# A change to a kernel

A Trainium2 kernel in raw Bass. Each change is traced through the code before it is run; then its result is given, and at the end why.

## The inputs

From the reference program:

~~~python
D_MODEL = 1024
BATCH = 1
SEQ = 256
DEPTH = 4
N_MIXERS = 3
N_A = (DEPTH + 2) // 3
N_B = (DEPTH + 1) // 3
N_C = DEPTH // 3
BLOCK = 128
N_META = 16
PAD = BLOCK - N_META
NEG = -1e30
DEEPNORM_ALPHA = (2.0 * DEPTH) ** 0.25
DEEPNORM_BETA = (8.0 * DEPTH) ** -0.25
LN_EPS = 1e-5
RMS_EPS = 1e-6
FOX_HEADS = 16
FOX_HEAD_DIM = 64
FOX_GATE_BIAS = 4.0
SWA_Q_HEADS = 16
SWA_KV_HEADS = 2
SWA_HEAD_DIM = 64
WINDOW = 128
ROPE_THETA = 500000.0
ROPE_DIM = SWA_HEAD_DIM // 4
MLA_HEADS = 16
MLA_Q_LORA = 384
MLA_KV_LORA = 256
MLA_NOPE = 64
MLA_ROPE = 32
MLA_V = 64
MLA_ROPE_THETA = 10000.0
D_FF = 2816
CONV_W = 3
kernel_name = "hybrid_fox_swa_mla_convffn_trunk"
~~~

The reference program's inputs, by name, type and shape:

~~~text
x: float32 [1, 256, 1024]
meta_tokens: float32 [16, 1024]
ln1_g: float32 [4, 1024]
ln1_b: float32 [4, 1024]
ln2_g: float32 [4, 1024]
ln2_b: float32 [4, 1024]
fox_w_in: float32 [2, 1024, 3088]
fox_b_f: float32 [2, 16]
fox_w_o: float32 [2, 1024, 1024]
swa_w_in: float32 [1, 1024, 1280]
swa_sinks: float32 [1, 16]
swa_w_o: float32 [1, 1024, 1024]
mla_w_a: float32 [1, 1024, 672]
mla_g_q: float32 [1, 384]
mla_g_kv: float32 [1, 256]
mla_w_uq: float32 [1, 384, 1536]
mla_w_ukv: float32 [1, 256, 2048]
mla_w_o: float32 [1, 1024, 1024]
ffn_w_in: float32 [4, 1024, 5632]
ffn_conv_w: float32 [4, 3, 5632]
ffn_conv_b: float32 [4, 5632]
ffn_w_out: float32 [4, 2816, 1024]
~~~

## The kernel

This version passes the check below. Parts that the changes do not touch are left out, as marked.

~~~python
from contextlib import ExitStack
import numpy as np
import concourse.bass as bass
from concourse import mybir
F32 = mybir.dt.float32
F32R = mybir.dt.float32r
ALU = mybir.AluOpType
ACT = mybir.ActivationFunctionType
P = 128
D = 1024
DC = D // P
SEQ = 256
N_META = 16
T = SEQ + N_META
DEPTH = 4
ALPHA = (2.0 * DEPTH) ** 0.25
# ... lines 17 to 20 left out
HD = 64
ROPE_DIM = HD // 4
WINDOW = 128
Q_LORA, KV_LORA, MLA_ROPE = 384, 256, 32
D_FF = 2816
FC = D_FF // P
FA = 13
SPLIT = (FA + 1) // 2
# ... lines 29 to 35 stand in the diff
X_PARTS = 2
ROW = 288
PAIRS = HEADS // 2
ROPED0 = 1 + PAIRS + 1
CHUNKS = ((0, N_META), (N_META, N_META + P), (N_META + P, T))
SCOL = (0, 16, 160, 432)
SW = SCOL[3]
PCOL = (0, P, 3 * P)
# ... lines 44 to 46 left out
KINDS = tuple(("fox", "swa", "mla")[i % 3] for i in range(DEPTH))
K_ROWS = {"fox": HD + 1, "swa": HD, "mla": HD + MLA_ROPE}
SCALE = {"fox": HD ** -0.5, "swa": HD ** -0.5, "mla": (HD + MLA_ROPE) ** -0.5}
class Stage:
    def __init__(self, name, panels, units, body=None, banks=BANKS, shift=0):
        self.name, self.panels, self.units, self.banks, self.shift = name, panels, units, banks, shift
        self.body = body or len(panels)
        self.turns = len(panels) // self.body
        self.body_units = units // max(1, self.turns)
    def new_units(self, j):
        before = {u for p in self.panels[:j] for u, _, _ in p}
        return sorted({u for u, _, _ in self.panels[j]} - before)
def whole(name, n, body=None, banks=BANKS, shift=0):
# ... lines 60 to 70 left out
def down(name):
    one = [(u, t, sum(DOWN_TILES[:u]) + t) for u in range(3) for t in range(DOWN_TILES[u])]
    return Stage(name, [[(3 * j + u, t, k) for u, t, k in one] for j in range(DC)], 3 * DC, 4)
MIXER = {
    "fox": [whole("v", 8, 4), whole("qk", 16, banks=2), whole("o", 8, 4)],
    "swa": [whole("vk", 2), whole("q", 8, banks=2), whole("o", 8, 4, shift=2)],
    "mla": [whole("a", 6), rope_head("r"), Stage("vt", [], 2, body=1), latent_pairs("qk"), whole("o", 8, 4)],
}
FFN = [whole("up", 2 * FC, 4), down("down")]
def plan():
    u = p = 0
    layers = []
    for kind in KINDS:
        stages = {}
        for s in MIXER[kind] + FFN:
            stages[s.name] = (s, u, p)
            u += s.units
            p += len(s.panels)
        layers.append(stages)
    return layers, u, p
LAYERS, N_UNITS, _ = plan()
# ... lines 92 to 98 stand in the diff
    for name, width in (
        ("ident", P), ("ones", P), ("perm_swa", P), ("perm_mla", P),
        ("mask_causal", SW), ("mask_window", SW),
        ("cos_swa", T), ("sin_swa", T), ("cos_mla", T), ("sin_mla", T),
        ("ln", DEPTH * 2 * 2 * DC), ("conv", DEPTH * 2 * FC * 4), ("sinks", HEADS),
# ... lines 104 to 108 left out
CONST, N_CONST = const_columns()
INITS = 8
def build_program(nc, x, weights, consts, out):
    with ExitStack() as ctx:
        def sb(name, shape, dt=F32):
            return ctx.enter_context(nc.sbuf_tensor(name, shape, dt))
        def sem(name):
            return ctx.enter_context(nc.semaphore(name))
        h_all = sb("h", [P, DC + 2, T])
        h, squares = h_all[:, 0:DC], h_all[:, DC:DC + 2]
# ... lines 119 to 122 left out
        with nc.sbuf_tensor("keys", [P, HEADS, T], F32) as keys:
# ... lines 124 to 128 left out
        raw = [sb(f"raw{s}", [P, UNIT]) for s in range(RING)]
        w_hi = [sb(f"w_hi{s}", [P, UNIT], F32R) for s in range(RING)]
        w_lo = [sb(f"w_lo{s}", [P, UNIT], F32R) for s in range(RING)]
# ... lines 132 to 145 left out
        totals = sb("totals", [P, 2, T])
        rstd = sb("rstd", [P, T])
        eps = sb("eps", [P, 4])
        lat_col = sb("lat_col", [P, 2, 3])
        q_scale = sb("q_scale", [P, 3])
        ps = ctx.enter_context(nc.psum_tensor("ps", [P, 8, 512], F32))
# ... lines 152 to 155 left out
        ident, ones = c("ident"), c("ones")
        ln_par = c("ln").rearrange("p (n two k) -> p n two k", two=2, k=DC)
        conv_par = c("conv").rearrange("p (l j w) -> p l j w", l=DEPTH, w=4)
        gate_parts = [g[:].rearrange("p (n k m) -> p n k m", n=2, k=DC) for g in (gate_hi, gate_lo)]
        x_view = x.rearrange("k p t -> p k t")
        raw_landed = [sem(f"raw_landed{s}") for s in range(RING)]
        x_landed = [sem(f"x_landed{n}") for n in range(X_PARTS)]
        const_landed, out_stored = sem("const_landed"), sem("out_stored")
        hi_ready, lo_ready, w_used = sem("hi_ready"), sem("lo_ready"), sem("w_used")
        panel_done, bank_free = sem("panel_done"), sem("bank_free")
# ... lines 166 to 172 stand in the diff
        exped, normed, transposed = sem("exped"), sem("normed"), sem("transposed")
        pt_copied, mixed = sem("pt_copied"), sem("mixed")
        o_hi, o_split = sem("o_hi"), sem("o_split")
        v_turned, v_copied = sem("v_turned"), sem("v_copied")
        gate_hi_done, gate_split = sem("gate_hi_done"), sem("gate_split")
# ... lines 178 to 185 stand in the diff
        dve_own, act_own, pool_own = sem("dve_own"), sem("act_own"), sem("pool_own")
        class Own:
            def __init__(self, eng, s):
                self.eng, self.s, self.base, self.k = eng, s, 0, 0
# ... lines 190 to 195 left out
            def turned(self, turns):
                assert self.k == self.per, (self.k, self.per)
                self.base += turns * self.per
                self.k, self.looping = 0, False
            def link(self, ins):
                ins.then_inc(self.s, 1)
                self.k += 1
                value = self.i * self.per + (self.off + self.k) if self.looping else self.base + self.k
                self.eng.wait_ge(self.s, value)
        def bank(p, n=BANKS):
            return ps[:, p % n, 0:T]
        def at(buf, i):
            return buf[:, i, :] if isinstance(i, int) else \
# ... lines 209 to 214 stand in the diff
                return at((hid_hi, hid_lo)[part], k)
            return at(hid2[:, part], k - FA)
        def turns(eng, n, emit, first=0):
            if n - first == 1:
# ... lines 219 to 224 left out
        def _(sp):
            sp.dma_start(raw[0][:], weights[0]).then_inc(raw_landed[0], 16)
# ... lines 227 to 229 left out
            for u in range(1, RING):
                sp.dma_start(raw[u][:], weights[u]).then_inc(raw_landed[u], 16)
            sp.dma_start(cst[:], consts).then_inc(const_landed, 16)
            def unit(u, s):
                sp.wait_ge(lo_ready, u - (RING - 1))
                src = weights[u] if isinstance(u, int) else weights[bass.ds(u, 1)].rearrange("a p n -> p (a n)")
                sp.dma_start(raw[s][:], src).then_inc(raw_landed[s], 16)
            full = N_UNITS // RING
            with sp.Fori(1, full) as i:
                for s in range(RING):
                    unit(i * RING + s, s)
            for u in range(full * RING, N_UNITS):
                unit(u, u % RING)
            for chunk in range(DC):
                sp.wait_ge(out_ready, chunk + 1)
                sp.dma_start(out[chunk], h[:, chunk, N_META:T]).then_inc(out_stored, 16)
# ... lines 246 to 252 stand in the diff
                    pe.wait_ge(bank_free, freed)
                elif not (isinstance(pn, int) and pn < s.banks):
                    pe.wait_ge(bank_free, pn - (s.banks - 1))
                tiles = s.panels[j]
                new = set(s.new_units(j))
                for n, (u, t, k) in enumerate(tiles):
                    if n < k0:
                        continue
                    un = i * s.body_units + (u0 + u)
                    first = u in new
                    if first:
                        pe.wait_ge(lo_ready, un + 1)
# ... lines 265 to 270 stand in the diff
                    m = pe.matmul(b, whi, xhi, start=n == 0, stop=False)
                    if first and not (isinstance(un, int) and un == 0):
                        m.then_inc(w_used, 1)
                    pe.matmul(b, whi, xlo, start=False, stop=False)
                    m = pe.matmul(b, wlo, xhi, start=False, stop=n == len(tiles) - 1)
                m.then_inc(panel_done, 1)
            def leading_panels(s, u0, p0, rhs, ready, count, t0, ks=range(DC)):
                for k in ks:
                    ready(k)
                    for j in range(count):
                        b, slot = bank(p0 + j + s.shift)[:, t0:T], (u0 + j) % RING
                        if k == 0:
                            if p0 + j >= BANKS:
                                pe.wait_ge(bank_free, p0 if s.shift else p0 + j - (BANKS - 1))
                            pe.wait_ge(lo_ready, u0 + j + 1)
# ... lines 286 to 294 left out
            def leading_from_h(n, s, u0, p0, count, t0):
                slots = [(u0 + j) % RING for j in range(count)]
                banks = [bank(p0 + j + s.shift)[:, t0:T] for j in range(count)]
                for k in range(DC - 1):
                    at_k = slice(k * P, (k + 1) * P)
                    pe.wait_ge(norm_hi, 8 * n + k + 1)
                    for j, (b, slot) in enumerate(zip(banks, slots)):
                        if k == 0:
                            if p0 + j >= BANKS:
                                pe.wait_ge(bank_free, p0 if s.shift else p0 + j - (BANKS - 1))
                            pe.wait_ge(lo_ready, u0 + j + 1)
                        m = pe.matmul(b, w_hi[slot][:, at_k], h_hi[:, k, t0:T], start=k == 0, stop=False)
                        if k == 0 and j == 0 and u0:
                            m.then_inc(w_used, 1)
                        pe.matmul(b, w_lo[slot][:, at_k], h_hi[:, k, t0:T], start=False, stop=False)
                    pe.wait_ge(h_ready, 8 * n + k + 1)
                    for b, slot in zip(banks, slots):
                        pe.matmul(b, w_hi[slot][:, at_k], h_lo[:, k, t0:T], start=False, stop=False)
                at_k = slice((DC - 1) * P, DC * P)
                pe.wait_ge(h_ready, 8 * n + DC)
                for j, (b, slot) in enumerate(zip(banks, slots)):
                    m = pe.matmul(b, w_hi[slot][:, at_k], h_hi[:, DC - 1, t0:T], start=False, stop=False)
                    if j:
                        m.then_inc(w_used, 1)
# ... lines 319 to 325 stand in the diff
                    for j in range(s.body):
                        if isinstance(i, int) and i == 0 and j < lead:
                            if j == 0 and name in ("o", "down"):
                                leading_panels(s, u0, p0, rhs, ready, lead, t0, range(led, DC))
# ... lines 330 to 336 stand in the diff
                    for i in range(s.turns):
                        turn(i)
                elif lead:
                    turn(0)
                    turns(pe, s.turns, turn, first=1)
                else:
                    turns(pe, s.turns, turn)
# ... lines 344 to 369 left out
            def score_pair(a, kind, m):
# ... lines 371 to 378 left out
                for ch, (lo, hi) in enumerate(CHUNKS):
                    hi_q = max(hi, P)
                    for s in range(2):
                        r = HD * s
                        ins = pe.matmul(ps[0:hi_q - lo, 2 + s, SCOL[ch]:SCOL[ch + 1]],
                                        queries[r:r + HD, m, lo:hi_q], keys[r:r + HD, m if fox else m // 4, 0:hi],
                                        start=not fox, stop=not fox or ch == 2)
                ins.then_inc(scored, 2)
            def turn(a, hn):
# ... lines 388 to 399 left out
                one(N_META, 1, 0)
                one(N_META + P, 2, 0)
                one(PT1 + TAIL, 2, P).then_inc(transposed, 1)
            def mix(a, kind, m):
                pe.wait_ge(pt_copied, HEADS * a + 2 * m + 2)
                pe.wait_ge(o_split, PAIRS * a + m)
                for n, (t, lo, c0) in enumerate(((0, 0, 0), (1, P, PT1), (2, 2 * P, PT2))):
                    for s in range(2):
                        hn = 2 * m + s
                        col = (hn // 8 if kind == "swa" else hn) * HD
                        ins = pe.matmul(ps[HD * s:HD * s + HD, 6, lo:T], v_tok[:, t, col:col + HD],
                                        probs_t[:, s, c0:c0 + T - lo], start=n == 0, stop=n == 2)
# ... lines 412 to 421 stand in the diff
                pe.matmul(ps[:, 6, 0:T], ones, squares[:, 1, :], start=False, stop=True).then_inc(sq_mean_done, 1)
                if n < 2 * DEPTH - 1:
                    slot = LAYERS[(n + 1) // 2][NEXT[n]][1] % RING
                    pe.wait_ge(hi_ready, LAYERS[(n + 1) // 2][NEXT[n]][1] + 1)
                    with pe.Fori(0, WARM // 4):
                        for _ in range(4):
                            pe.matmul(ps[:, 7, 0:T], w_hi[slot][:, 0:P], w_hi[slot][:, P:P + T], start=True, stop=True)
            def third_panel(a, ks):
                s, u0, p0 = LAYERS[a]["o"]
                t0 = LAST_FROM["o"] if a == DEPTH - 1 else 0
                b, slot = bank(p0 + O_LEAD + s.shift)[:, t0:T], (u0 + O_LEAD) % RING
                pe.wait_ge(masked, HEADS * (a + 1))
                pe.wait_ge(lo_ready, u0 + O_LEAD + 1)
                for k in ks:
                    whi, wlo = (w[slot][:, k * P:(k + 1) * P] for w in (w_hi, w_lo))
# ... lines 437 to 440 left out
            def o_ready(a, kind, k):
                if k == 0:
                    pe.wait_ge(bank_free, LAYERS[a]["o"][2])
# ... lines 444 to 452 left out
            def lead_o(a, kind, ks):
                s, u0, p0 = LAYERS[a]["o"]
                t0 = LAST_FROM["o"] if a == DEPTH - 1 else 0
# ... lines 456 to 458 left out
            for a, kind in enumerate(KINDS):
# ... lines 460 to 515 left out
                elif kind == "swa":
# ... lines 517 to 521 left out
                    def swap(src, done, where=7):
# ... lines 523 to 525 left out
                        pe.matmul(ps[:, where, 0:T], perm, src, start=True, stop=True).then_inc(swapped, 1)
# ... lines 527 to 551 left out
                else:
# ... lines 553 to 555 left out
                    _, uv, _ = LAYERS[a]["vt"]
                    sq, uq, pq = LAYERS[a]["qk"]
                    def sum_squares(ks):
                        is_q = ks[0] == 0
                        for k in ks:
                            pe.wait_ge(lat_sq, k + 1)
                            if not is_q:
                                pe.matmul(ps[:, 6, 0:T], ones, y[:, k % 4, :], start=k == ks[0], stop=k == ks[-1])
                        cols = ((0, P), (N_META, N_META + P), (N_META + P, T)) if is_q else \
                            ((0, P), (P, 2 * P), (2 * P, T))
                        for n, (lo, hi) in enumerate(cols):
                            for k in ks:
                                ins = pe.matmul(ps[0:hi - lo, 5 if is_q else 4, n:n + 1], y[:, k % 4, lo:hi],
                                                ones[:, 0:1], start=k == ks[0], stop=k == ks[-1])
                        ins.then_inc(lat_sum, len(ks))
                    def swap(src):
                        pe.wait_ge(roped, n_swap[0])
                        pe.matmul(ps[:, 7, 0:T], perm, src, start=True, stop=True).then_inc(swapped, 1)
# ... lines 574 to 582 left out
                    def value_panel(n):
# ... lines 584 to 588 left out
                        for k in range(KT):
                            slot = (uv + k) % RING
                            if n == 0:
                                pe.wait_ge(lo_ready, uv + k + 1)
# ... lines 593 to 649 left out
                output(2 * a + 1, "down", from_hidden, lambda k: pe.wait_ge(hid_ready, FC * a + k + 1))
        @block.scalar
        def _(act):
            own = Own(act, act_own)
            def split_hi(u):
                u, slot, rounds = u
                act.wait_ge(raw_landed[slot], rounds * 16)
                if not (isinstance(u, int) and u < RING):
                    act.wait_ge(w_used, u - (RING - 1))
                act.activation(w_hi[slot][:], raw[slot][:], ACT.Copy).then_inc(hi_ready, 1)
            def units_of(layer, name, i, j):
                s, u0, _ = LAYERS[layer][name]
                for u in s.new_units(j):
                    first = u0 + u + AHEAD
                    if isinstance(i, int) and i * s.body_units + first >= N_UNITS:
                        continue
# ... lines 666 to 678 stand in the diff
                    for i in range(s.turns):
                        turn(i)
                else:
                    turns(act, s.turns, turn)
                own.turned(s.turns)
            n_v = [0]
            def copy_value(m, where):
                act.wait_ge(v_turned, n_v[0] + m + 1)
                b = ps[:, where]
# ... lines 688 to 690 left out
            def exps(a, kind, hn):
# ... lines 692 to 695 left out
                if kind == "swa":
                    a0, _ = CONST["sinks"]
                    act.activation(sink_exp[:, s, :], stats[:, s, 0, :], ACT.Exp, bias=cst[:, a0 + hn:a0 + hn + 1])
                for ch, (lo, hi) in enumerate(CHUNKS):
                    r = hi - lo
                    ins = act.activation(probs[0:r, hn % 4, PCOL[ch]:PCOL[ch] + hi],
# ... lines 702 to 704 left out
                ins.then_inc(exped, 1)
# ... lines 706 to 713 left out
            def out_hi(a, m):
                act.wait_ge(mixed, PAIRS * a + m + 1)
                act.activation(hid_hi[:, m, :], ps[:, 6, 0:T], ACT.Copy).then_inc(o_hi, 1)
            def split_panel(a, name, j):
                for u in units_of(a, name, 0, j):
                    split_hi(u)
            def square(n, k):
                p0 = LAYERS[n // 2]["down" if n % 2 else "o"][2]
                act.wait_ge(bank_free, p0 + k + 1)
                if k >= 2:
                    act.wait_ge(sums_added, 6 * n + max(1, k - 2))
                elif n and k == 1:
                    act.wait_ge(sq_mean_done, n)
                act.activation(squares[:, k % 2, :], h[:, k, :], ACT.Square).then_inc(squared, 1)
# ... lines 728 to 737 stand in the diff
                act.activation(mean, ps[:, 5, 0:T], ACT.Copy).then_inc(mean_copied, 1)
                act.wait_ge(var_done, n + 1)
                own.link(act.activation(rstd[:], rstd[:], ACT.Ln, bias=eps[:, 0:1]))
                act.activation(rstd[:], rstd[:], ACT.Exp, scale=-0.5).then_inc(std_done, 1)
                last = n == 2 * DEPTH - 1
                for k in range(DC):
                    act.wait_ge(rescaled, 8 * n + k + 1)
                    beta = ln_par[:, n, 1, k:k + 1]
                    if last:
                        act.activation(h[:, k, :], h[:, k, :], ACT.Identity, bias=beta).then_inc(out_ready, 1)
                    else:
                        act.activation(h_hi[:, k, :], h[:, k, :], ACT.Identity, bias=beta).then_inc(norm_hi, 1)
            def affine(n, ks):
                for k in ks:
# ... lines 752 to 757 stand in the diff
                    act.wait_ge(x_landed[k * X_PARTS // DC], 16)
                act.activation(h_hi[:, k, :], h[:, k, :], ACT.Copy).then_inc(norm_hi, 1)
            for u in range(1, AHEAD):
                split_hi((u, u, 1))
            n_fox = 0
            for a, kind in enumerate(KINDS):
                if kind == "fox":
                    pq = LAYERS[a]["qk"][2]
                    def gate_act_ops():
# ... lines 767 to 775 left out
                        act.activation(lnu, u1, ACT.Ln).then_inc(gate_act, 1)
# ... lines 777 to 788 left out
                    def take_q(m):
                        act.wait_ge(panel_done, pq + 2 * m + 1)
                        act.activation(queries[:, m, :], bank(pq + 2 * m, 2), ACT.Copy,
                                       scale=SCALE["fox"]).then_inc(taken, 1)
# ... lines 793 to 838 left out
                else:
                    pa = LAYERS[a]["a"][2]
                    g0 = CONST["rms_g"][0]
                    def open_latent(k):
                        act.wait_ge(panel_done, pa + k + 1)
                        if k >= 4:
                            act.wait_ge(lat_sum, k - 3)
# ... lines 846 to 855 stand in the diff
                            open_latent(j)
                        if j < 4:
# ... lines 858 to 867 stand in the diff
                    _, uv, _ = LAYERS[a]["vt"]
                    sq, _, pq = LAYERS[a]["qk"]
                    def take_r(r):
                        p = pr + r
# ... lines 872 to 875 left out
                        act.activation(y[:, 2 + r % 2, :], bank(p, 2), ACT.Copy).then_inc(bank_free, 1)
                    def copy_vt(n):
                        chunk, half = n // 2, n % 2
# ... lines 879 to 885 stand in the diff
                        p = pq + 2 + 2 * m
                        act.wait_ge(panel_done, p + 1)
                        for s in range(2):
                            ins = act.activation(queries[0:HD, 2 * m + s, :], bank(p, 2)[HD * s:HD * s + HD], ACT.Copy)
                        ins.then_inc(q_taken, 1)
                    for r in range(2):
                        take_r(r)
                    split_unit(ur + AHEAD)
                    for n in range(6):
                        copy_vt(n)
                        if n == 0:
                            split_unit(uv + AHEAD)
                    split_unit(uv + 1 + AHEAD)
# ... lines 899 to 927 left out
                def silu(k, slot):
                    act.wait_ge(bank_free, k * 2 + (pu + 1 - 2 * FC * a))
                    act.activation(y[:, 2 * slot, :], y[:, 2 * slot, :], ACT.Silu).then_inc(silu_done, 1)
                def hidden_hi(k, dst):
                    act.wait_ge(gate_mul, k + 1)
                    act.activation(dst, gated[:], ACT.Copy).then_inc(hid_hi_done, 1)
                def up_turn(least):
                    def turn(i):
                        for j in range(4):
# ... lines 937 to 951 left out
                            act.activation(y[:, j, :], bank(pu + j), ACT.Identity,
                                           scale=col(2), bias=col(3)).then_inc(conv_begun, 1)
                    return turn
                turns(act, 1, up_turn(0))
                turns(act, SPLIT, up_turn(2), first=1)
                turns(act, FC // 2, up_turn(2 * SPLIT), first=SPLIT)
                silu(FC * a + FC - 1, 1)
                hidden_hi(FC * a + FC - 1, hidden(0, FC - 1))
                output(2 * a + 1, "down")
        @block.gpsimd
        def _(pool):
            own = Own(pool, pool_own)
            pool.memset(dec[:].bitcast(F32), 0.0).then_inc(init_done, 1)
            pool.memset(eps[:, 0:1], LN_EPS).then_inc(init_done, 1)
            pool.memset(eps[:, 1:2], RMS_EPS).then_inc(init_done, 1)
            pool.memset(eps[:, 3:4], RMS_EPS * SCALE["mla"] ** -2).then_inc(init_done, 1)
# ... lines 968 to 973 stand in the diff
                    pool.tensor_tensor(h[:, k, :], h[:, k, :], mean, ALU.subtract).then_inc(centered, 1)
            pool.wait_ge(init_done, INITS)
            pool.wait_ge(const_landed, 16)
            for a, kind in enumerate(KINDS):
# ... lines 978 to 990 left out
                def gate(k, slot, hi, lo):
                    pool.wait_ge(bank_free, k * 2 + (pu + 2 - 2 * FC * a))
# ... lines 993 to 995 left out
                    pool.tensor_tensor(gated[:], y[:, 2 * slot, :], y[:, 2 * slot + 1, :],
                                       ALU.mult).then_inc(gate_mul, 1)
                    pool.wait_ge(hid_hi_done, k + 1)
                    pool.tensor_tensor(lo, gated[:], hi.bitcast(F32), ALU.subtract).then_inc(hid_ready, 1)
# ... lines 1000 to 1012 left out
        def _(dve):
            own = Own(dve, dve_own)
            copy = dve.tensor_copy
            def tt(out_, a_, b_, op):
                return dve.tensor_tensor(out_, a_, b_, op)
            def split_lo(u, slot):
                dve.wait_ge(hi_ready, u + 1)
                tt(w_lo[slot][:], raw[slot][:], w_hi[slot][:].bitcast(F32), ALU.subtract).then_inc(lo_ready, 1)
            def split_units(layer, name, i, j):
                s, u0, _ = LAYERS[layer][name]
                for u in s.new_units(j):
                    first = u0 + u + AHEAD
                    if isinstance(i, int) and i * s.body_units + first >= N_UNITS:
                        continue
                    split_lo(i * s.body_units + first, first % RING)
            def gemm(layer, name, evac, links=0, before=None, straight=False, late=None):
                s, u0, p0 = LAYERS[layer][name]
                def turn(i):
                    if links is not None:
# ... lines 1032 to 1038 stand in the diff
                            for u in s.new_units(j)[:-1]:
                                if i * s.body_units + u0 + u + AHEAD < N_UNITS:
                                    split_lo(i * s.body_units + u0 + u + AHEAD, (u0 + u + AHEAD) % RING)
                            late()
                        if before is not None:
# ... lines 1044 to 1051 stand in the diff
                else:
                    turns(dve, s.turns, turn)
                if links is not None:
                    own.turned(s.turns)
            def rope(qn, swap_no, cos, sin, dst, rows=P, where=7):
                tt(y[0:rows, 0, :], qn[0:rows], cos[0:rows], ALU.mult)
                dve.wait_ge(swapped, swap_no)
                own.link(tt(y[0:rows, 1, :], ps[0:rows, where, 0:T], sin[0:rows], ALU.mult))
                return tt(dst, y[0:rows, 0, :], y[0:rows, 1, :], ALU.add)
            def mask_scores(a, kind, hn):
# ... lines 1062 to 1064 left out
                for ch, (lo, hi) in enumerate(CHUNKS):
                    r, cols = hi - lo, slice(SCOL[ch], SCOL[ch + 1])
                    ins = dve.tensor_tensor_reduce(
# ... lines 1068 to 1071 left out
                ins.then_inc(masked, 1)
            def normalise(a, kind, hn):
# ... lines 1074 to 1080 left out
                for ch, (lo, hi) in enumerate(CHUNKS):
                    pr = probs[0:hi - lo, hn % 4, PCOL[ch]:PCOL[ch] + hi]
                    ins = dve.tensor_scalar(pr, pr, rinv[0:hi - lo, s, ch:ch + 1], None, ALU.mult)
                ins.then_inc(normed, 1)
            def out_lo(a, m):
                dve.wait_ge(o_hi, PAIRS * a + m + 1)
                tt(hid_lo[:, m, :], ps[:, 6, 0:T], hid_hi[:, m, :].bitcast(F32), ALU.subtract).then_inc(o_split, 1)
            def output(n, stage):
                def with_square(i):
                    return h_all[:, i:DC + i % 2 + 1:DC + i % 2 - i]
                def add_sums(k):
                    dve.wait_ge(squared, 8 * n + k + 1)
                    if k > 1:
                        dve.wait_ge(sums_added, 6 * n + k - 1)
                    elif n:
                        dve.wait_ge(sq_mean_done, n)
                    tt(totals[:], with_square(0) if k == 1 else totals[:], with_square(k),
                       ALU.add).then_inc(sums_added, 1)
# ... lines 1099 to 1106 left out
                def join(i, j, b, pn):
                    k = i * 4 + j
                    dve.scalar_tensor_tensor(h[:, k, :], h[:, k, :], ALPHA, b,
                                             ALU.mult, ALU.add).then_inc(bank_free, 1)
                gemm(n // 2, stage, join, links=None, before=before, straight=True, late=add_last)
                last = n == 2 * DEPTH - 1
                dve.wait_ge(mean_squared, n + 1)
# ... lines 1114 to 1120 stand in the diff
                def lo_part(k):
                    dve.wait_ge(norm_hi, 8 * (n + 1) + k + 1)
                    dve.scalar_tensor_tensor(h_lo[:, k, :], h[:, k, :], ln_par[:, n, 1, k:k + 1],
                                             h_hi[:, k, :].bitcast(F32), ALU.add, ALU.subtract).then_inc(h_ready, 1)
                for k in range(DC):
                    if k >= CENTER_DVE:
                        dve.wait_ge(centered, (DC - CENTER_DVE) * n + k - CENTER_DVE + 1)
                    dve.scalar_tensor_tensor(h[:, k, :], h[:, k, :], ln_par[:, n, 0, k:k + 1], rstd[:],
                                             ALU.mult, ALU.mult).then_inc(rescaled, 1)
                    if k and not last:
                        lo_part(k - 1)
                if not last:
                    lo_part(DC - 1)
            split_lo(0, 0)
            for k in range(DC):
                dve.wait_ge(norm_hi, k + 1)
                tt(h_lo[:, k, :], h[:, k, :], h_hi[:, k, :].bitcast(F32), ALU.subtract).then_inc(h_ready, 1)
# ... lines 1138 to 1140 left out
            for a, kind in enumerate(KINDS):
                if kind == "fox":
# ... lines 1143 to 1160 left out
                    def decay_rows():
# ... lines 1162 to 1169 left out
                        tt(dec[32:48], row, dec[0:16].bitcast(F32), ALU.subtract).then_inc(decay_done, 1)
# ... lines 1171 to 1175 left out
                    def before_v(i, j):
                        m = i * 4 + j
                        if m == 1 and a == 0:
                            dve.wait_ge(const_landed, 16)
                            dve.wait_ge(gate_hi_done, 1)
                            tt(gate_lo[:], c("gate_w"), gate_hi[:].bitcast(F32), ALU.subtract).then_inc(gate_split, 1)
# ... lines 1182 to 1211 left out
                elif kind == "swa":
# ... lines 1213 to 1226 left out
                    def rope_keys():
                        own.link(rope(q_rope[:, 0, :], base, cos, sin, q_rope[:, 0, :], where=6))
                        for g in range(2):
                            for r in range(2):
                                ins = copy(keys[64 * r:64 * r + 64, g, :], q_rope[64 * g:64 * g + 64, 0, :])
                        ins.then_inc(roped, 1)
# ... lines 1233 to 1236 left out
                    for m in range(PAIRS + 2):
# ... lines 1238 to 1247 left out
                        if m < PAIRS:
                            split_units(a, "q", 0, m)
                            dve.wait_ge(panel_done, pq + m + 1)
                            dve.tensor_scalar(queries[:, m, :], bank(pq + m, 2), SCALE["swa"], None,
                                              ALU.mult).then_inc(bank_free, 1)
# ... lines 1253 to 1256 left out
                else:
                    cos, sin = c("cos_mla"), c("sin_mla")
                    g0 = CONST["rms_g"][0]
                    sr, ur, pr = LAYERS[a]["r"]
                    _, uv, _ = LAYERS[a]["vt"]
                    sq, _, pq = LAYERS[a]["qk"]
                    kv_rstd = squares[:, 1, :]
                    def close_latent(i, j, b, pn):
# ... lines 1265 to 1267 left out
                        dve.wait_ge(lat_hi, j + 1)
                        dve.scalar_tensor_tensor(hid_lo[:, LAT + j, :], b, cst[:, g0 + j:g0 + j + 1],
                                                 hid_hi[:, LAT + j, :].bitcast(F32), ALU.mult,
                                                 ALU.subtract).then_inc(bank_free, 1)
                    def split_unit(u):
# ... lines 1273 to 1282 stand in the diff
                        dve.wait_ge(swapped, base)
                        tt(scores[0:32, 1, 0:T], ps[0:32, 7, 0:T], sin[0:32], ALU.mult).then_inc(roped, 1)
                        dve.wait_ge(roped, base)
                        tt(scores[0:32, 0, 0:T], scores[0:32, 0, 0:T], scores[0:32, 1, 0:T],
                           ALU.add).then_inc(key_roped, 1)
                    def rope_r(m):
                        dve.wait_ge(bank_free, pr + m + 1)
                        dve.wait_ge(lat_sum, QT + KT)
                        dve.wait_ge(roped, base + m)
                        tt(y[:, 0, :], y[:, 2 + m % 2, :], cos, ALU.mult)
                        dve.wait_ge(swapped, base + m + 1)
                        own.link(tt(y[:, 1, :], ps[:, 7, 0:T], sin, ALU.mult))
                        for t in range(4):
                            r = slice(32 * t, 32 * t + 32)
                            ins = tt(queries[64:96, 4 * m + t, :], y[r, 0, :], y[r, 1, :], ALU.add)
                        ins.then_inc(roped, 1)
                    def take_k(m):
# ... lines 1300 to 1302 left out
                        tt(keys[0:64, 2 * m, :], b[0:64], kv_rstd[0:64], ALU.mult)
                        tt(keys[0:64, 2 * m + 1, :], b[64:128], kv_rstd[64:128], ALU.mult).then_inc(bank_free, 2)
                    gemm(a, "a", close_latent, links=None, straight=True)
                    n_swap += 1
                    base = n_swap
                    assert base == ROPED0
                    scales()
                    rope_key_rows()
                    split_unit(ur + AHEAD)
# ... lines 1312 to 1318 stand in the diff
                        split_units(a, "qk", 0, r)
                    for m in range(PAIRS + 1):
                        if m == PAIRS:
                            out_lo(a, m - 4)
# ... lines 1323 to 1344 left out
                def conv(i, j, b, pn):
# ... lines 1346 to 1350 left out
                    dve.wait_ge(conv_begun, i * 4 + (2 * FC * a + j + 1))
                    own.link(dve.scalar_tensor_tensor(yj[:, 1:T], b[:, 0:T - 1], col(1), yj[:, 1:T],
                                                      ALU.mult, ALU.add))
                    dve.scalar_tensor_tensor(yj[:, 2:T], b[:, 0:T - 2], col(0), yj[:, 2:T],
                                             ALU.mult, ALU.add).then_inc(bank_free, 1)
# ... lines 1356 to 1360 left out
def units(w, per_unit=1):
    a = panels(w)
    n, _, kt, _ = a.shape
# ... lines 1364 to 1474 left out
~~~

## The check

Each version is built for the chip and then run in the instruction-level simulator with its race detector on. The run must end, and the outputs must be finite and agree with the reference within bounds. A version can fail by a data race, a semaphore race, a deadlock, NaN or inf, wrong values, a read of memory that it has not written, or a refusal by the build. The simulator fills memory that was never written with NaN and refuses most reads of bytes that still belong to an earlier tile.

## Change 1, to the kernel above

~~~diff
--- before.py
+++ after.py
@@ -29,7 +29,7 @@
 LAT = 8
 UNIT = 8 * P
 RING = 4
-CENTER_DVE = 5
+CENTER_DVE = 3
 AHEAD = RING - 1
 BANKS = 4
 O_LEAD, O_LED = 2, 6
@@ -92,7 +92,9 @@
 NEXT = [s for a, kind in enumerate(KINDS) for s in
         ("up", MIXER[KINDS[a + 1]][0].name if a + 1 < DEPTH else None)]
 LAST_FROM = {"o": N_META - 2, "up": N_META - 2, "down": N_META}
-WARM = 28
+WARM = 16
+TABLES = "natural_log_exp_and_others"
+SUMS_AT = {"o": DC - 2, "down": FC - 4}
 ROPES = [sum({"fox": 0, "swa": 1 + 8, "mla": 1 + 4}[k] for k in KINDS[:a + 1]) for a in range(DEPTH)]
 def const_columns():
     at, n = {}, 0
@@ -166,7 +168,7 @@
         init_done = sem("init_done")
         mean_done, mean_squared, mean_copied = sem("mean_done"), sem("mean_squared"), sem("mean_copied")
         sq_mean_done, var_done, std_done = sem("sq_mean_done"), sem("var_done"), sem("std_done")
-        sums_added, centered = sem("sums_added"), sem("centered")
+        sums_added, centered, tail_lo = sem("sums_added"), sem("centered"), sem("tail_lo")
         squared, rescaled, norm_hi = sem("squared"), sem("rescaled"), sem("norm_hi")
         affine_done, h_ready, out_ready = sem("affine_done"), sem("h_ready"), sem("out_ready")
         taken, scored, masked = sem("taken"), sem("scored"), sem("masked")
@@ -178,8 +180,8 @@
         gate_done, gate_act, decay_done = sem("gate_done"), sem("gate_act"), sem("decay_done")
         swapped, roped, rope_key = sem("swapped"), sem("roped"), sem("rope_key")
         key_roped = sem("key_roped")
-        lat_sq, lat_sum, lat_std, lat_hi, lat_scale = (
-            sem(n) for n in ("lat_sq", "lat_sum", "lat_std", "lat_hi", "lat_scale"))
+        lat_sq, lat_sum, lat_std, lat_hi = (
+            sem(n) for n in ("lat_sq", "lat_sum", "lat_std", "lat_hi"))
         vt_done, vt_copied, q_taken = (sem(n) for n in ("vt_done", "vt_copied", "q_taken"))
         conv_begun, silu_done, gate_mul, hid_hi_done, hid_ready = (
             sem(n) for n in ("conv_begun", "silu_done", "gate_mul", "hid_hi_done", "hid_ready"))
@@ -209,6 +211,9 @@
                 buf[:, bass.ds(i, 1), :].rearrange("p o t -> p (o t)")
         def v_t(m):
             return q_rope[:, m % 4, :]
+        def last_unit(n, stage):
+            s, u0, _ = LAYERS[n // 2][stage]
+            return u0 + s.units - 1 + AHEAD
         def hidden(part, k):
             k, least = k if isinstance(k, tuple) else (k, k)
             if least < FA:
@@ -246,7 +251,7 @@
             sp.wait_ge(out_stored, 16 * DC)
         @block.tensor
         def _(pe):
-            def panel(s, u0, p0, i, j, rhs, ready, t0, freed=None, k0=0):
+            def panel(s, u0, p0, i, j, rhs, ready, t0, freed=None, k0=0, within=None):
                 pn = i * s.body + (p0 + j)
                 b = bank(p0 + j + s.shift, s.banks)[:, t0:T]
                 if freed is not None:
@@ -265,6 +270,8 @@
                         new.discard(u)
                     if ready is not None and j == 0 and isinstance(i, int) and i == 0:
                         ready(k)
+                    if within is not None:
+                        within(k)
                     slot = (u0 + u) % RING
                     whi, wlo = w_hi[slot][:, t * P:(t + 1) * P], w_lo[slot][:, t * P:(t + 1) * P]
                     xhi, xlo = (x_part[:, t0:T] for x_part in rhs(k))
@@ -319,7 +326,7 @@
                     pe.matmul(b, w_hi[slot][:, at_k], h_lo[:, DC - 1, t0:T], start=False, stop=False)
                     pe.matmul(b, w_lo[slot][:, at_k], h_hi[:, DC - 1, t0:T],
                               start=False, stop=True).then_inc(panel_done, 1)
-            def gemm(layer, name, rhs, ready=None, after=None, lead=0, straight=False, led=0):
+            def gemm(layer, name, rhs, ready=None, after=None, lead=0, straight=False, led=0, last_within=None):
                 s, u0, p0 = LAYERS[layer][name]
                 t0 = LAST_FROM.get(name, 0) if layer == DEPTH - 1 else 0
                 def turn(i):
@@ -330,7 +337,10 @@
                             elif j == 0:
                                 leading_from_h(2 * layer + (name == "up"), s, u0, p0, lead, t0)
                         else:
-                            panel(s, u0, p0, i, j, rhs, ready, t0, None, O_LED if name == "o" and i == 0 and j == O_LEAD else 0)
+                            ending = last_within is not None and i == s.turns - 1 and j == s.body - 1
+                            panel(s, u0, p0, i, j, rhs, ready, t0, None,
+                                  O_LED if name == "o" and i == 0 and j == O_LEAD else 0,
+                                  last_within if ending else None)
                         if after is not None:
                             after(i, j)
                 if straight:
@@ -412,10 +422,12 @@
                 ins.then_inc(mixed, 1)
             def output(n, stage, rhs, ready=None, after=None, lead=0, led=0):
                 p0 = LAYERS[n // 2][stage][2]
-                gemm(n // 2, stage, rhs, ready, after, lead=lead, straight=True, led=led)
-                pe.wait_ge(sums_added, 6 * (n + 1))
-                pe.matmul(ps[:, 5, 0:T], ones, totals[:, 0, :], start=True, stop=False)
-                pe.matmul(ps[:, 6, 0:T], ones, totals[:, 1, :], start=True, stop=False)
+                def sums(k):
+                    if k == SUMS_AT[stage]:
+                        pe.wait_ge(sums_added, 6 * (n + 1))
+                        pe.matmul(ps[:, 5, 0:T], ones, totals[:, 0, :], start=True, stop=False)
+                        pe.matmul(ps[:, 6, 0:T], ones, totals[:, 1, :], start=True, stop=False)
+                gemm(n // 2, stage, rhs, ready, after, lead=lead, straight=True, led=led, last_within=sums)
                 pe.wait_ge(bank_free, p0 + 8)
                 pe.matmul(ps[:, 5, 0:T], ones, h[:, 7, :], start=False, stop=True).then_inc(mean_done, 1)
                 pe.wait_ge(squared, 8 * n + 8)
@@ -666,13 +678,18 @@
                     yield (i * s.body_units + first, first % RING,
                            i * (s.body_units // RING) + (first // RING + 1)
                            if s.turns > 1 else first // RING + 1)
-            def gemm(layer, name, evac=None, links=0, straight=False):
+            def gemm(layer, name, evac=None, links=0, straight=False, early=None):
                 s, _, p0 = LAYERS[layer][name]
                 def turn(i):
                     own.turn(i, links)
                     for j in range(s.body):
-                        for u in units_of(layer, name, i, j):
+                        us = list(units_of(layer, name, i, j))
+                        for m, u in enumerate(us):
+                            if early is not None and m == len(us) - 1 and i == s.turns - 1 and j == s.body - 1:
+                                early()
                             split_hi(u)
+                        if early is not None and not us and i == s.turns - 1 and j == s.body - 1:
+                            early()
                         if evac is not None:
                             evac(i, j, i * s.body + (p0 + j))
                 if straight:
@@ -728,10 +745,11 @@
             def output(n, stage):
                 def after(i, j, pn):
                     k = i * 4 + j
-                    if k:
+                    if 0 < k < DC - 1:
                         square(n, k - 1)
-                gemm(n // 2, stage, after, straight=True)
-                act.activation(eps[:, 2:3], eps[:, 0:1], ACT.Ln)
+                if n % 2:
+                    act.preload_act_table_set(TABLES)
+                gemm(n // 2, stage, after, straight=True, early=lambda: square(n, DC - 2))
                 square(n, 7)
                 act.wait_ge(mean_done, n + 1)
                 act.activation(mean_sq, ps[:, 5, 0:T], ACT.Square).then_inc(mean_squared, 1)
@@ -752,6 +770,7 @@
                     act.wait_ge(h_ready, 8 * (n + 1) + k + 1)
                     act.activation(h[:, k, :], h[:, k, :], ACT.Identity,
                                    bias=ln_par[:, n, 1, k:k + 1]).then_inc(affine_done, 1)
+            act.preload_act_table_set(TABLES)
             split_hi((0, 0, 1))
             for k in range(DC):
                 if k % (DC // X_PARTS) == 0:
@@ -846,10 +865,10 @@
                         act.activation(y[:, k % 4, :], bank(pa + k), ACT.Square).then_inc(lat_sq, 1)
                         act.activation(hid_hi[:, LAT + k, :], bank(pa + k), ACT.Identity,
                                        scale=cst[:, g0 + k:g0 + k + 1]).then_inc(lat_hi, 1)
-                    def latent_root(dst, src, n):
+                    def latent_log(dst, src, n):
                         over = (SCALE["mla"] ** -2, 1.0)[n]
                         rows = dst.shape[0]
-                        return act.activation(dst, src, ACT.Sqrt, scale=float(D) / (Q_LORA, KV_LORA)[n] * over,
+                        return act.activation(dst, src, ACT.Ln, scale=float(D) / (Q_LORA, KV_LORA)[n] * over,
                                               bias=eps[0:rows, (3, 1)[n]:(4, 2)[n]])
                     def after_a(i, j, pn):
                         if j < 5:
@@ -858,10 +877,15 @@
                             affine(2 * a - 1, (2 * j, 2 * j + 1))
                     gemm(a, "a", after_a)
                     act.wait_ge(lat_sum, QT + KT)
-                    latent_root(lat_col[:, 1, 0:2], ps[:, 4, 0:2], 1)
-                    latent_root(lat_col[0:N_META, 1, 2:3], ps[0:N_META, 4, 2:3], 1)
-                    latent_root(lat_col[:, 0, :], ps[:, 5, 0:3], 0).then_inc(lat_std, 1)
-                    latent_root(squares[:, 1, :], ps[:, 6, 0:T], 1).then_inc(lat_std, 1)
+                    cols = lat_col[:].rearrange("p n c -> p (n c)")
+                    kv_rstd = squares[:, 1, :]
+                    latent_log(cols[:, 3:5], ps[:, 4, 0:2], 1)
+                    latent_log(cols[0:N_META, 5:6], ps[0:N_META, 4, 2:3], 1)
+                    own.link(latent_log(cols[:, 0:3], ps[:, 5, 0:3], 0))
+                    act.activation(cols[:, 0:5], cols[:, 0:5], ACT.Exp, scale=-0.5)
+                    act.activation(cols[0:N_META, 5:6], cols[0:N_META, 5:6], ACT.Exp, scale=-0.5).then_inc(lat_std, 1)
+                    own.link(latent_log(kv_rstd, ps[:, 6, 0:T], 1))
+                    act.activation(kv_rstd, kv_rstd, ACT.Exp, scale=-0.5).then_inc(lat_std, 1)
                     def split_unit(u):
                         split_hi((u, u % RING, u // RING + 1))
                     sr, ur, pr = LAYERS[a]["r"]
@@ -879,7 +903,7 @@
                         rows = min(T, (chunk + 1) * P) - chunk * P
                         act.wait_ge(vt_done, n + 1)
                         if n == 0:
-                            act.wait_ge(lat_scale, 1)
+                            act.wait_ge(lat_std, 1)
                         act.activation(v_tok[0:rows, chunk, half * 512:half * 512 + 512], ps[0:rows, 2 + n % 2],
                                        ACT.Copy, scale=lat_col[0:rows, 1, chunk:chunk + 1]).then_inc(vt_copied, 1)
                     def take_q(m):
@@ -968,6 +992,12 @@
             for buf, value in ((stats, 1.0), (v_tok, 0.0), (probs_t, 0.0), (probs, 0.0)):
                 pool.memset(buf[:], value).then_inc(init_done, 1)
             def norm(n, stage):
+                if n < 2 * DEPTH - 1:
+                    u = last_unit(n, stage)
+                    slot = u % RING
+                    pool.wait_ge(hi_ready, u + 1)
+                    pool.tensor_tensor(w_lo[slot][:], raw[slot][:], w_hi[slot][:].bitcast(F32),
+                                       ALU.subtract).then_inc(tail_lo, 1)
                 pool.wait_ge(mean_copied, n + 1)
                 pool.wait_ge(squared, 8 * n + 8)
                 for k in range(CENTER_DVE, DC):
@@ -1032,7 +1062,6 @@
                         own.turn(i, links)
                     for j in range(s.body):
                         ending = late is not None and i == s.turns - 1 and j == s.body - 1
-                        last_unit = (s.units - 1 + u0 + AHEAD, (s.units - 1 + u0 + AHEAD) % RING)
                         if not ending:
                             split_units(layer, name, i, j)
                         else:
@@ -1044,8 +1073,6 @@
                             before(i, j)
                         dve.wait_ge(panel_done, i * s.body + (p0 + j + 1))
                         evac(i, j, bank(p0 + j + s.shift), i * s.body + (p0 + j))
-                        if ending and last_unit[0] < N_UNITS:
-                            split_lo(*last_unit)
                 if straight:
                     for i in range(s.turns):
                         turn(i)
@@ -1114,7 +1141,12 @@
                 dve.wait_ge(sq_mean_done, n + 1)
                 tt(rstd[:], ps[:, 6, 0:T], mean_sq, ALU.subtract).then_inc(var_done, 1)
                 dve.wait_ge(mean_copied, n + 1)
-                for k in range(CENTER_DVE):
+                ins = tt(h[:, 0, :], h[:, 0, :], ps[:, 5, 0:T], ALU.subtract)
+                if not last:
+                    dve.wait_ge(tail_lo, n + 1)
+                    ins = tt(h[:, 1, :], h[:, 1, :], ps[:, 5, 0:T], ALU.subtract)
+                    ins.then_inc(lo_ready, 1)
+                for k in range(1 if last else 2, CENTER_DVE):
                     ins = tt(h[:, k, :], h[:, k, :], ps[:, 5, 0:T], ALU.subtract)
                 own.link(ins)
                 dve.wait_ge(std_done, n + 1)
@@ -1273,10 +1305,7 @@
                         split_lo(u, u % RING)
                     def scales():
                         dve.wait_ge(lat_std, 1)
-                        dve.reciprocal(lat_col[0:N_META, 1, 2:3], lat_col[0:N_META, 1, 2:3])
-                        dve.reciprocal(lat_col[:, 1, 0:2], lat_col[:, 1, 0:2]).then_inc(lat_scale, 1)
-                        own.link(dve.reciprocal(q_scale[:], lat_col[:, 0, :]))
-                        own.link(dve.tensor_scalar(q_scale[:], q_scale[:], -1.0, None, ALU.mult))
+                        own.link(dve.tensor_scalar(q_scale[:], lat_col[:, 0, :], -1.0, None, ALU.mult))
                     def rope_key_rows():
                         dve.wait_ge(bank_free, LAYERS[a]["a"][2] + 6)
                         own.link(tt(scores[0:32, 0, 0:T], gated[0:32, :], cos[0:32], ALU.mult))
@@ -1312,7 +1341,6 @@
                     rope_r(0)
                     split_unit(uv + AHEAD)
                     dve.wait_ge(lat_std, 2)
-                    own.link(dve.reciprocal(kv_rstd, kv_rstd))
                     rope_r(1)
                     split_unit(uv + 1 + AHEAD)
                     for r in range(2):
~~~

### Trace

1. Inventory, in diff order.
   - Constants: `CENTER_DVE` 5→3, `WARM` 28→16, new `TABLES` and `SUMS_AT` (o: 6, down: 18).
   - Semaphores: `tail_lo` added, `lat_scale` removed. New helper `last_unit(n, stage)`.
   - PE: `panel` gains `within(k)`. `output` issues the two `totals` matmuls (banks 5, 6) inside the last panel.
   - ACT: `early` runs `square(n, 6)` before the last `split_hi`. The dummy Ln on `eps[:, 2:3]` goes, and table preloads appear. The MLA roots become Ln then Exp(-0.5) on `lat_col` and `squares[:, 1]`. `copy_vt` waits on `lat_std`.
   - Pool: `norm` splits the last unit into `w_lo`, then increments `tail_lo`.
   - DVE: drops that split, increments `lo_ready` on the centring of `h[:, 1]`, and drops the reciprocals.

2. Can `sums` on PE lock up, stage "o"? In panel 7, k=0 waits for unit u0+7 and its first matmul increments `w_used`. At k=6 PE waits for `sums_added` 6(n+1). DVE reaches `late()` after evacuating panel 6. `add_sums(6)` needs `squared` 8n+7, which comes from ACT's `early()`. With one new unit, `m == len(us) - 1` holds at m=0, so `early()` precedes `split_hi`. `square(n, 6)` needs `bank_free` p0+7 (the join of panel 6) and `sums_added` 6n+4. Neither needs panel 7, and DVE's additions stand before its wait for `panel_done` p0+8. The bodies of `before` and `add_last` are left out, but both calls come before that wait. No cycle.

3. The same for "down", i=1, j=3: new units are u0+21..23, and the units to split are u0+24..26. ACT splits u0+24 (`w_used` ≥ u0+21) and u0+25 (≥ u0+22), then runs `early()`. PE supplies those counts from the first matmuls of units 21 and 22. Is k=18 past them? FC is 22 over three units of at most 8 tiles (UNIT is 8·P). The first two hold at most 16 and the third at least 6, so k=18 is in the third and the counts are out. Unit 23's own `lo_ready` was given a panel earlier. In the last layer u0+24 = `N_UNITS`, so `us` is empty and the `not us` branch calls `early()` once. Eight squares per n remain: `0 < k < DC - 1` gives 0..5, `early` gives 6, then 7.

4. Does opening banks 5 and 6 in the middle of a panel harm another group? The panel sits in bank (p0+7+shift)%4, which is 0..3. As the Trainium skill's PSUM page states, `first_mm` clears only its own bank and quadrants, so the panel's sum survives. Bank 6 held the attention output, and every "o" tile was already consumed by panel 0, after `o_split`. Bank 5's earlier readers were ACT's copy and DVE's centring, which DVE's own link put before the additions that PE waits on. The closing matmuls still wait for `bank_free` p0+8 and `squared` 8n+8.

5. `squares` reuse: square 6 overwrites slot 0, last holding square 4, consumed by addition 4; the wait for 6n+4 matches. Square 7 waits for 6n+5, covering square 5. Closed by the counts.

6. Pool split, n=0: u = u0+7+3, slot u%4. Are the old bytes of `w_lo[slot]` free? `hi_ready` u+1 means ACT passed `w_used` ≥ u-3, so every matmul of unit u-4 is done. Is `raw[slot]` kept? SP reloads that slot for unit u+4 only at `lo_ready` ≥ u+1. That count comes from DVE's `ins.then_inc(lo_ready, 1)`, issued after `tail_lo` n+1. PE reading `w_lo[slot]` also waits for u+1. The chain runs Pool → `tail_lo` → DVE → `lo_ready`, on completions. Operands are SBUF only, and the F32R output with a bitcast input matches Pool's existing `lo` write.

7. Is the number of `lo_ready` increments kept? Before, one per stage if `last_unit[0] < N_UNITS`; now one when n < 7. For n=7 the unit is `N_UNITS`+2, past the end; for n=6 (the "o" of layer 3) the FFN units follow. Equal. DVE's next split comes later in its program, so the count stays in unit order.

8. Could the late increment starve something before `mean_copied`? PE's last panel needs only up to unit u-3. The warm-up waits for `hi_ready` of u-2. SP's load of unit u+1 needs `lo_ready` u-2, and u+3 needs u, all earlier splits. Only unit u+4 stalls. Pool's wait for `hi_ready` u+1 precedes `mean_copied` in ACT's program order, so Pool is not newly held before anything but the norm. No deadlock here.

9. Centring: DVE does 0, 1, 2, with `own.link` on k=2 when not last, an instruction separate from the one carrying `lo_ready`. At n=7 `range(1, 3)` covers 1 and 2. Pool does 3..7, five per n; DVE waits for 5n+k-2, so k=3 waits for 5n+1 and k=7 for 5n+5. Does Pool overwrite `h[:, 3]` while DVE or ACT reads it? DVE's additions lead through `sums_added`, PE and `mean_done` to `mean_copied`; the squares are covered by 8n+8.

10. MLA logs: flat columns 3:5 and 5:6 are `lat_col[:, 1, 0:2]` and `[0:16, 1, 2:3]`; 0:3 are row 0. The link stands on the third Ln. ACT's queue is strict FIFO, so Exp over 0:5 reads written data. Exp on column 5 touches only the 16 written rows. exp(-0.5·ln(v)) is 1/sqrt(v), so `q_scale` = -`lat_col[:, 0]` equals the old negated reciprocal. Bias and scale are unchanged, and v is positive.

11. Removed waits: `copy_vt` had `lat_scale` 1 and now has `lat_std` 1, incremented by the last column Exp. That Exp follows the one over 0:5, and both are on ACT. `kv_rstd` has its own linked Ln and Exp. The first printed DVE reader after it, `take_k`, stands behind `dve.wait_ge(lat_std, 2)`. Other lines using the removed reciprocal are not printed, and none of the printed ones names `lat_scale`.

12. Tables: the preload names the set holding both ln and exp. Copy and identity are filler in every set. The Trainium skill's ScalarE page says a compiler pass puts a load before every activation that needs one, so Silu and later Ln stay right. Whether the builder accepts `preload_act_table_set` cannot be read here. Dropping the dummy removes a write to the unused column 2 of `eps`.

13. Weighing: no printed fault stands. The riskiest new access is Pool's write of `w_lo[slot]`, closed by `pool.wait_ge(hi_ready, u + 1)` before it and `dve.wait_ge(tail_lo, n + 1)` ahead of the `lo_ready` increment. The next is the wait inside the last panel, closed by `early()` preceding the last split. The remaining doubt is the preload call and the lines left out. The forecast is that the version passes.

Verdict before the run: it passes the check (chance of passing: 87 in 100).

### Result

The version passed the check.

## Why change 1 passed

A near version failed with a semaphore race:

~~~text
SemaphoreRace: Pool (I-11083) increments semaphore 109:lo_ready from 102 to 103 and is not ordered after SP (I-14088)'s wait for it >= 101, which can be met by DVE (I-12133) (incremented it to 101) and also by this update: on hardware the wait may pass after either.
~~~

From that version to this one:

~~~diff
--- before.py
+++ after.py
@@ -169,5 +169,5 @@
         mean_done, mean_squared, mean_copied = sem("mean_done"), sem("mean_squared"), sem("mean_copied")
         sq_mean_done, var_done, std_done = sem("sq_mean_done"), sem("var_done"), sem("std_done")
-        sums_added, centered = sem("sums_added"), sem("centered")
+        sums_added, centered, tail_lo = sem("sums_added"), sem("centered"), sem("tail_lo")
         squared, rescaled, norm_hi = sem("squared"), sem("rescaled"), sem("norm_hi")
         affine_done, h_ready, out_ready = sem("affine_done"), sem("h_ready"), sem("out_ready")
@@ -998,5 +998,5 @@
                     pool.wait_ge(hi_ready, u + 1)
                     pool.tensor_tensor(w_lo[slot][:], raw[slot][:], w_hi[slot][:].bitcast(F32),
-                                       ALU.subtract).then_inc(lo_ready, 1)
+                                       ALU.subtract).then_inc(tail_lo, 1)
                 pool.wait_ge(mean_copied, n + 1)
                 pool.wait_ge(squared, 8 * n + 8)
@@ -1142,10 +1142,13 @@
                 tt(rstd[:], ps[:, 6, 0:T], mean_sq, ALU.subtract).then_inc(var_done, 1)
                 dve.wait_ge(mean_copied, n + 1)
-                for k in range(CENTER_DVE):
+                ins = tt(h[:, 0, :], h[:, 0, :], ps[:, 5, 0:T], ALU.subtract)
+                if not last:
+                    dve.wait_ge(tail_lo, n + 1)
+                    ins = tt(h[:, 1, :], h[:, 1, :], ps[:, 5, 0:T], ALU.subtract)
+                    ins.then_inc(lo_ready, 1)
+                for k in range(1 if last else 2, CENTER_DVE):
                     ins = tt(h[:, k, :], h[:, k, :], ps[:, 5, 0:T], ALU.subtract)
                 own.link(ins)
                 dve.wait_ge(std_done, n + 1)
-                if not last:
-                    dve.wait_ge(lo_ready, last_unit(n, stage) + 1)
                 def lo_part(k):
                     dve.wait_ge(norm_hi, 8 * (n + 1) + k + 1)
~~~

`lo_ready` is read as a unit count: `sp.wait_ge(lo_ready, u - (RING - 1))` takes value v to mean that units 0 to v-1 are split. Moving one split to Pool could most easily break this.

In the near version Pool itself incremented `lo_ready`. Its only printed guard was `pool.wait_ge(hi_ready, u + 1)`, which orders it after ACT's split of unit u (and, through `w_used`, after DVE's splits up to unit u-3) but not, in "down", after DVE's splits of units u-2 and u-1. The message shows Pool's update from 102 to 103 unordered with SP's wait for 101, which DVE's update to 101 was meant to satisfy. That wait matches the load of unit 104 into slot 0, whose `raw` holds unit 100; Pool's increment could stand in for DVE's split of unit 100. The near version's later DVE wait on `lo_ready` came after the increment and could not order it.

Here Pool increments `tail_lo`. DVE executes `dve.wait_ge(tail_lo, n + 1)` and then, on completion of the `h[:, 1, :]` subtraction, `ins.then_inc(lo_ready, 1)`. In the printed lines every `lo_ready` increment is now DVE's, in unit order, with Pool's write before it. The deciding rule, that a wait must not be met by a different increment ordered neither after the wait nor after the increments it counts, fits the message. The near version was not run on a chip.

The trace in hindsight. The forecast was right. Steps 6 and 7 decided it: the chain "Pool → `tail_lo` → DVE → `lo_ready`" and the count kept "in unit order".

Step 4 is false in "Bank 5's earlier readers were ACT's copy and DVE's centring": in the MLA layer `ps[:, 5, 0:3]` is also read, by `latent_log`, earlier on ACT.

Step 10 is false in "strict FIFO, so Exp over 0:5 reads written data". Queue order alone is not enough; the skill's VectorE page reports a stale ScalarE accumulator result used as the next `scale`. The `own.link` on the third Ln makes ACT wait before that Exp.

The pass settles the builder's acceptance of `preload_act_table_set`, and that the left-out lines of steps 2 and 11 held no fault the check catches.

To carry over. When part of a counted series moves to another engine, check that its increment is ordered after the earlier ones, or after the wait itself, wherever a wait reads the semaphore as a count. A separate semaphore, waited on by the original incrementer before it adds the count, keeps that order.
